# A change to a kernel

A Trainium2 kernel in raw Bass. Each change is traced through the code before it is run; then its result is given, and at the end why.

## The inputs

From the reference program:

~~~python
D_MODEL = 2048
BATCH = 1
SEQ = 256
DEPTH = 1
GLA_HEADS = 4
GLA_DK = 256
GLA_DV = 512
GLA_GATE_RANK = 16
GLA_GATE_TEMP = 16.0
GLA_CHUNK = 64
DSA_HEADS = 16
DSA_HEAD_DIM = 128
IDX_HEADS = 16
IDX_DIM = 64
DSA_TOPK = 256
DSA_QBLOCK = 128
MEM_LEN = 256
XATTN_HEADS = 4
XATTN_HEAD_DIM = D_MODEL // XATTN_HEADS
PEER_HEADS = 8
PEER_NKEYS = 128
PEER_NEXPERTS = PEER_NKEYS * PEER_NKEYS
PEER_KEY_DIM = 256
PEER_HALF = PEER_KEY_DIM // 2
PEER_TOPK = 16
PEER_BLOCK = 64
ROPE_THETA = 10000.0
RMS_EPS = 1e-6
IN_WIDTHS = (
    GLA_HEADS * GLA_DK,
    GLA_HEADS * GLA_DK,
    GLA_HEADS * GLA_DV,
    GLA_HEADS * GLA_DV,
    GLA_GATE_RANK,
    DSA_HEADS * DSA_HEAD_DIM,
    DSA_HEAD_DIM,
    DSA_HEAD_DIM,
    IDX_HEADS * IDX_DIM,
    IDX_DIM,
    IDX_HEADS,
    D_MODEL,
    D_MODEL,
)
IN_DIM = sum(IN_WIDTHS)
kernel_name = "hybrid_gla_dsa_peer_block"
_drawn_inputs = setup_inputs
def setup_inputs(seed: int = 0) -> dict:
    key = jax.random.key(seed)
    ks = jax.random.split(key, 24)
    f32 = jnp.float32
    D = D_MODEL
    L = DEPTH
    def nrm(k, shape, scale):
        return jax.random.normal(k, shape, f32) * scale
    def gain(k, shape):
        return 1.0 + 0.02 * jax.random.normal(k, shape, f32)
    return {
        "x": nrm(ks[0], (BATCH, SEQ, D), 1.0),
        "mem": nrm(ks[1], (BATCH, MEM_LEN, D), 1.0),
        "positions": jnp.broadcast_to(jnp.arange(SEQ, dtype=jnp.int32), (BATCH, SEQ)),
        "norm_mix_g": gain(ks[2], (L, D)),
        "w_in": nrm(ks[3], (L, D, IN_DIM), D ** -0.5),
        "gla_gate_w2": nrm(ks[4], (L, GLA_GATE_RANK, GLA_HEADS * GLA_DK), GLA_GATE_RANK ** -0.5),
        "gla_gate_b": nrm(ks[5], (L, GLA_HEADS * GLA_DK), 0.1),
        "gla_head_norm_g": gain(ks[6], (L, GLA_HEADS, GLA_DV)),
        "w_proj_gla": nrm(ks[7], (L, GLA_HEADS * GLA_DV, D), (GLA_HEADS * GLA_DV) ** -0.5),
        "w_proj_dsa": nrm(ks[8], (L, DSA_HEADS * DSA_HEAD_DIM, D), (DSA_HEADS * DSA_HEAD_DIM) ** -0.5),
        "w_out": nrm(ks[9], (L, D, D), D ** -0.5),
        "norm_x_g": gain(ks[10], (L, D)),
        "norm_mem_g": gain(ks[11], (L, D)),
        "w_xq": nrm(ks[12], (L, D, XATTN_HEADS * XATTN_HEAD_DIM), D ** -0.5),
        "w_xk": nrm(ks[13], (L, D, XATTN_HEADS * XATTN_HEAD_DIM), D ** -0.5),
        "w_xv": nrm(ks[14], (L, D, XATTN_HEADS * XATTN_HEAD_DIM), D ** -0.5),
        "w_xo": nrm(ks[15], (L, XATTN_HEADS * XATTN_HEAD_DIM, D), (XATTN_HEADS * XATTN_HEAD_DIM) ** -0.5),
        "norm_ffn_g": gain(ks[16], (L, D)),
        "peer_wq": nrm(ks[17], (L, D, PEER_HEADS * PEER_KEY_DIM), D ** -0.5),
        "peer_sub_keys": nrm(ks[18], (L, PEER_HEADS, 2, PEER_NKEYS, PEER_HALF), PEER_HALF ** -0.5),
        "peer_u": nrm(ks[19], (L, PEER_NEXPERTS, D), D ** -0.5),
        "peer_v": nrm(ks[20], (L, PEER_NEXPERTS, D), 0.5),
        "norm_final_g": gain(ks[21], (D,)),
    }
def setup_inputs(seed=0):
    import zlib
    import numpy as np
    out = dict(_drawn_inputs(seed))
    spreads = {}
    factors = {'gla_head_norm_g': 2.787,
     'norm_x_g': 4.819,
     'norm_mem_g': 3.886,
     'norm_final_g': 7.622,
     'norm_ffn_g': 5.867}
    for name, (base, spread) in spreads.items():
        noise = np.random.default_rng([zlib.crc32(name.encode()), seed]).standard_normal(out[name].shape)
        drawn = base * np.exp(spread * noise) if base else spread * noise
        out[name] = jnp.asarray(drawn.astype(out[name].dtype))
    for name, factor in factors.items():
        out[name] = (out[name] * factor).astype(out[name].dtype)
    return out
~~~

## The kernel

This version passes the check below. Parts that the changes do not touch are left out, as marked.

~~~python
from contextlib import ExitStack, contextmanager
import numpy as np
import concourse.bass as bass
from concourse import mybir
F32 = mybir.dt.float32
F32R = mybir.dt.float32r
I32 = mybir.dt.int32
U32 = mybir.dt.uint32
ALU = mybir.AluOpType
ACT = mybir.ActivationFunctionType
AX = mybir.AxisListType
P = 128
T = 256
TT = T // P
D = 2048
KT = D // P
CH = 256
UQ = 4
UK = KT // UQ
EPS = 1e-6
GLA_H, DK, DV, RANK = 4, 256, 512, 16
GATE_TEMP = 16.0
DSA_H, DH, IDX_H, IDX_D = 16, 128, 16, 64
TOPK = min(256, T // 4)
XH, XD = 4, D // 4
PEER_H, NKEYS, PTOP = 8, 128, 16
GROUPS = TT * PEER_H
# ... lines 28 to 34 stand in the diff
LATE_ROWS = 2 * PTOP * len(LATE)
LATE_STEP = 24
THIRD_TILE = 32
UNIT = 4
UNITS = T // UNIT
# ... lines 40 to 46 stand in the diff
                  ("d_q", DSA_H * DH), ("d_k", DH), ("d_v", DH), ("i_q", IDX_H * IDX_D), ("i_k", IDX_D), ("i_w", IDX_H),
                  ("gate_a", D), ("gate_b", D)):
    COL[_name] = _at
    _at += _w
IN_DIM = _at
IQ = 0
DQ = IQ + 2
GB = DQ + 4
GL = GB + 8
GA = GL + 12
XK = GA + 8
WO = XK + 4
XV = WO + 4
XQ = XV + 4
XO = XQ + 4
PQ = XO + 4
END = PQ + 4
LEVELS = (64, 32, 16, 8, 4, 2, 1)
C_IDENT = 0
C_MASK = P
C_COLS = C_MASK + P * len(LEVELS)
C_IOTA = C_COLS + 8
C_END = C_IOTA + NKEYS
INV_D, SGN_D, INV_I, SGN_I, EPSC = range(C_COLS, C_COLS + 5)
G_MIX, G_X, G_MEM, G_FFN, G_HEAD, G_BIAS, G_ROWS = 0, 16, 32, 48, 64, 80, 88
TWO_PI_1 = 6.28125
TWO_PI_2 = 0.00193500518798828125
TWO_PI_3 = 2 * np.pi - TWO_PI_1 - TWO_PI_2
ROUND = 1.5 * 2.0 ** 23
PI = 3.1415925
HIDDEN = -1.0e38
TAKEN = -3.0e38
NEG = -1.0e30
def constants():
    c = np.zeros((P, C_END), np.float32)
    c[:, C_IDENT:C_IDENT + P] = np.eye(P, dtype=np.float32)
    j, i = np.arange(P)[:, None], np.arange(P)[None, :]
    for n, m in enumerate(LEVELS):
        c[:, C_MASK + n * P:C_MASK + (n + 1) * P] = (j // (2 * m) == i // (2 * m)) & (j % (2 * m) < m) & (i % (2 * m) >= m)
    for d, inv, sgn in ((DH, INV_D, SGN_D), (IDX_D, INV_I, SGN_I)):
        freq = np.float32(10000.0) ** (-np.arange(0, d, 2, dtype=np.float32) / np.float32(d))
        k = np.arange(P) % d
        c[:, inv] = freq[k % (d // 2)]
        c[:, sgn] = np.where(k < d // 2, -1.0, 1.0)
    c[:, EPSC] = EPS
    c[:, C_IOTA:] = np.arange(NKEYS, dtype=np.float32)
    return c
class Chain:
    def __init__(self, eng, sem, apart):
        self.eng, self.sem, self.apart, self.base, self.n = eng, sem, apart, 0, 0
    def __call__(self, *steps):
        for ins in steps:
            ins.then_inc(self.sem, 1)
            self.n += 1
        self.apart(self.sem, self.base + self.n)
    @contextmanager
    def loop(self, lo, hi, per):
        start = self.base + self.n
        with self.eng.Fori(lo, hi) as i:
            self.base, self.n = i * per + (start - lo * per), 0
            yield i
            assert self.n == per, f"the body has {self.n} chained steps, not {per}"
        self.base, self.n = start + (hi - lo) * per, 0
class Apart:
    def __init__(self, eng, met):
        self.eng, self.met, self.value = eng, met, eng.alloc_register("wait_value")
    def __call__(self, sem, value):
        if isinstance(value, int):
            wait(self.eng, sem, value)
        else:
            self.eng.reg_mov(self.value, value)
            self.eng.wait_ge(self.met, 1)
            self.eng.wait_ge(sem, self.value)
def wait(eng, sem, value):
    if not isinstance(value, int) or value > 0:
        eng.wait_ge(sem, value)
def hybrid_block(nc, a):
    ctx = ExitStack()
    sems = {}
    def sem(name):
        if name not in sems:
            sems[name] = ctx.enter_context(nc.semaphore(name))
        return sems[name]
    base = (nc.sbuf_base + 63) // 64 * 64
    K = 1024
    def sb(name, shape, at, dt=F32):
        return nc.alloc_sbuf_tensor_at("b_" + name, [P] + list(shape), dt, offset=base + int(at))[:]
    RAW, HI, LO, ACTV, ATTN, HT, SCR, MRG, WRK, SML = (0, 32 * K, 48 * K, 64 * K, 96 * K, 128 * K, 144 * K, 160 * K,
                                                       176 * K, 192 * K)
    raw = sb("raw", [2 * UQ, UK, CH], RAW)
    w_hi = sb("w_hi", [UQ, UK, CH], HI, F32R)
    w_lo = sb("w_lo", [UQ, UK, CH], LO, F32R)
    act_hi = sb("act_hi", [KT, T], ACTV, F32R)
    act_lo = sb("act_lo", [KT, T], ACTV + 16 * K, F32R)
    att_hi = sb("att_hi", [KT, T], ATTN, F32R)
    att_lo = sb("att_lo", [KT, T], ATTN + 16 * K, F32R)
    hT = sb("hT", [KT, T], HT)
    scr = sb("scr", [KT, T], SCR)
    merged = sb("merged", [KT, T], MRG)
    xN = sb("xN", [TT, D], MRG)
    kcT = sb("kcT", [KT, T], MRG)
    vcN = sb("vcN", [TT, D], WRK)
    memN = sb("memN", [TT, D], SCR)
    memT = sb("memT", [KT, T], WRK)
    SMALLW = 3 * P + IDX_H + RANK
    ROWS = DH + IDX_H + RANK
    small_w = sb("small_w", [KT, SMALLW], ATTN)
    cos_d, sin_d, cos_i, sin_i = (sb(n, [T], WRK + k * K) for k, n in enumerate(("cos_d", "sin_d", "cos_i", "sin_i")))
    kiT = sb("kiT", [T], WRK + 4 * K)
    kdT = sb("kdT", [T], WRK + 5 * K)
    vdN = sb("vdN", [TT, DH], WRK + 6 * K)
    score = sb("score", [3 * P], WRK + 7 * K)
    sel_work = sb("sel_work", [3 * P], WRK + 8.5 * K)
    keep = sb("keep", [3 * P], WRK + 10 * K)
    relu = sb("relu", [2, 3 * P], WRK + 11.5 * K)
    idx_w = sb("idx_w", [TT, IDX_H], WRK + 14.5 * K)
    top8 = sb("top8", [8], WRK + 14.75 * K)
    pos_i = sb("pos_i", [T], WRK + 7 * K, I32)
    pos_f = sb("pos_f", [T], WRK + 8 * K)
    angle = sb("angle", [T], WRK + 9 * K)
    turns = sb("turns", [T], WRK + 10 * K)
    qbuf = sb("qbuf", [2, 2, T], SCR)
    swap = sb("swap", [2, T], SCR + 4 * K)
    rot = sb("rot", [2, T], SCR + 6 * K)
    probs = sb("probs", [4, 3, P], SCR + 8 * K)
    cum = sb("cum", [2 * GLA_H, T], WRK)
    attn = sb("attn", [3, P], WRK + 8 * K)
    decay = [sb(f"decay{n}", [2, T], WRK + (9.5 + 2 * n) * K) for n in range(2)]
    osq = sb("osq", [4, T], WRK + 9.5 * K)
    gz = sb("gz", [8, T], SCR)
    ge = sb("ge", [8, T], SCR + 8 * K)
    qg = sb("qg", [2, T], SCR)
    kg = sb("kg", [2, T], SCR + 2 * K)
    onorm = sb("onorm", [4, T], SCR)
    vg = sb("vg", [TT, DV], SCR + 4 * K)
    swish = sb("swish", [4, T], SCR + 8 * K)
    zlev = [sb("zlev0", [2, T], SCR + 12 * K), sb("zlev1", [2, T], SCR + 14 * K), sb("zlev2", [2, T], WRK + 13.5 * K)]
    qx = sb("qx", [2, 4, T], SCR)
    px = sb("px", [2, TT, T], SCR + 8 * K)
    pxT = sb("pxT", [2, TT, T], SCR + 12 * K)
    hN = sb("hN", [TT, D], WRK)
    xnN = sb("xnN", [TT, D], HT)
    skN = sb("skN", [2 * PEER_H, P], MRG)
    skT = sb("skT", [2 * PEER_H, P], MRG + 8 * K)
    qp = sb("qp", [2, 2, T], MRG)
    sims = sb("sims", [GROUPS, 2, NKEYS], SCR)
    R = MRG + 4 * K
    sc2 = sb("sc2", [2, NKEYS], R + K)
    cand = sb("cand", [PTOP, PTOP], R + 2 * K)
    cand2 = sb("cand2", [PTOP, PTOP], R + 3 * K)
    u_ring = sb("u_ring", [RING, D], ACTV)
    u_first = sb("u_first", [RING // 2, D], RAW)
    spread = sb("spread", [TT, NKEYS, P], RAW)
# ... lines 200 to 206 stand in the diff
    e_lo = sb("e_lo", [2, BATCH, T], MRG + 8 * K, F32R)
    v_raw = [sb(f"v_raw{n}", [D], at) for n, at in enumerate((HT, WRK + 8 * K, RAW + 72 * K))]
    v_hi = sb("v_hi", [2, VCOLS], SCR, F32R)
    v_lo = [sb(f"v_lo{n}", [VCOLS], at, F32R) for n, at in enumerate((SCR + 8 * K, SCR + 12 * K, WRK, WRK + 4 * K))]
    gfin = sb("gfin", [D], HT)
    consts = sb("consts", [C_END], SML)
    s1 = SML + 4 * ((C_END + 7) // 8 * 8)
    ones = sb("ones", [T], s1)
    gains = sb("gains", [G_ROWS], s1 + K)
    g_low = sb("g_low", [T], s1 + K + 384)
    rstd = sb("rstd", [T], s1 + 2 * K + 384)
    masked = sb("masked", [TT, P], s1 + 3 * K + 384)
    sg = sb("sg", [2, 2, T], s1 + 4 * K + 384)
    low_rows = sb("low_rows", [TT, RANK], s1 + 5 * K + 384)
    gain_rows = sb("gain_rows", [P], s1 + 4 * K + 384)
    w2 = sb("w2", [GLA_H * DK], WRK + 11.5 * K)
    isel_all = sb("isel_all", [2, GROUPS * PTOP], s1 + 4 * K + 384)
    w_all = sb("w_all", [GROUPS * PTOP], s1 + 6 * K + 384)
    turned = sb("turned", [3, T], SML + 4 * C_MASK)
    onehot = sb("onehot", [PTOP, PTOP], s1)
    idx_all = sb("idx_all", [GROUPS * PTOP], s1 + K + 384, U32)
    gates_all = sb("gates_all", [GROUPS * PTOP], s1 + 2 * K + 384)
    s0 = s1 + 3 * K + 384
    tv = sb("tv", [2, PTOP], s0)
    ti = sb("ti", [2, PTOP], s0 + 128, U32)
    tif = sb("tif", [2, PTOP], s0 + 256)
    cv = sb("cv", [PTOP], s0 + 384)
    ci = sb("ci", [PTOP], s0 + 448, U32)
    cpart = sb("cpart", [2, PTOP], s0 + 512, U32)
    cpartf = sb("cpartf", [2, PTOP], s0 + 640)
    s2 = s1 + 8 * K + 384
    negmax = sb("negmax", [8], s2)
    psums = sb("psums", [8], s2 + 32)
    prec = sb("prec", [8], s2 + 64)
    gsum = sb("gsum", [8], s2 + 96)
    stat = sb("stat", [8], s2 + 128)
    egate = sb("egate", [PTOP], s2 + 160)
    dots = sb("dots", [PTOP], s2 + 224)
    gelu = sb("gelu", [PTOP], s2 + 288)
    assert base + s2 + 352 <= nc.sbuf_usable_end
    ident = consts[:, C_IDENT:C_IDENT + P]
    def const(n):
        return consts[:, n:n + 1]
    def mask(n):
        return consts[:, C_MASK + n * P:C_MASK + (n + 1) * P]
    bank = [nc.alloc_psum_tensor(f"bank{n}", [P, 512], F32)[:] for n in range(8)]
    proj = [bank[c].rearrange("p (n t) -> p n t", n=2) for c in range(2)]
    w_landed = [sem(f"w_landed{s}") for s in range(2 * UQ)]
    w_high = sem("w_high")
    w_split = sem("w_split")
    units_used = sem("units_used")
    bank_free = [sem(f"bank_free{c}") for c in range(2)]
    def unit(p, c, q=0):
        return 8 * p + 4 * c + q
    def halves(x, m):
        return x.rearrange("p a (n s m) -> p (a n) s m", s=2, m=m)
    def load_pair(sp, apart, p, sources):
        for c, (w, col) in enumerate(sources):
            rows = w.rearrange("(q k p) n -> q p k n", q=UQ, p=P)
            for q in range(UQ):
                apart(w_split, unit(p, c, q) - 2 * UQ + 1)
                sp.dma_start(raw[:, UQ * c + q], rows[q][:, :, bass.ds(col, CH)]).then_inc(w_landed[UQ * c + q], 16)
    def split_high(act, p, c):
        for q in range(UQ):
            act.wait_ge(w_landed[UQ * c + q], p * 16 + 16)
            wait(act, units_used, unit(p, c, q) - UQ + 1)
            act.activation(w_hi[:, q], raw[:, UQ * c + q], ACT.Copy).then_inc(w_high, 1)
    def split_low(dve, p, c):
        for q in range(UQ):
            dve.wait_ge(w_high, unit(p, c, q) + 1)
            dve.tensor_tensor(w_lo[:, q], raw[:, UQ * c + q], w_hi[:, q].bitcast(F32), ALU.subtract).then_inc(w_split, 1)
    def multiply(pe, p, c, hi, lo, tokens_out=False, operand=None):
        wait(pe, bank_free[c], p)
        for q in range(UQ):
            pe.wait_ge(w_split, unit(p, c, q) + 1)
            if operand is not None:
                operand_ready(pe, operand, q + 1)
            for n in range(2):
                for k in range(UK):
# ... lines 286 to 298 left out
        evac(p, 0)
        if not last:
            split(eng, p + 1, 0)
        evac(p, 1)
    def nothing(p, c):
        pass
    NORMS = {"x": (0, 0), "mem": (2, 2), "h2": (6, 2), "h3": (10, 2)}
    OPERANDS = ("x", "mem", "merged", "h2", "h3")
    BY_BOTH = ("x", "h3")
    LOW_BY_POOL = {"x": (3,), "mem": (0, 1, 2, 3), "merged": (3,), "h2": (0, 1, 2, 3), "h3": (3,)}
    def nth(names, tag, per=1):
        return list(names).index(tag) * per
    def squares(eng, tag, src, quarters, on_activation=True):
        for q in quarters:
            k = slice(4 * q, 4 * q + 4)
            if on_activation:
                eng.activation(scr[:, k], src[:, k], ACT.Square).then_inc(sem("squares_activation"), 1)
            else:
                eng.tensor_tensor(scr[:, k], src[:, k], src[:, k], ALU.mult).then_inc(sem("squares_vector"), 1)
    def sum_tiles(dve, tag):
        act_before, dve_before = NORMS[tag]
        dve.wait_ge(sem("squares_activation"), act_before + (2 if tag in BY_BOTH else 4))
        if tag in BY_BOTH:
            dve.wait_ge(sem("squares_vector"), dve_before + 2)
        dve.tensor_reduce(rstd, scr.rearrange("p k t -> p t k"), AX.X, ALU.add).then_inc(sem("tile_sums"), 1)
    def norm_sum(pe, tag):
        pe.wait_ge(sem("tile_sums"), nth(NORMS, tag) + 1)
        pe.matmul(bank[6][:, 0:T], ones[:, 0:P], rstd, start=True, stop=True).then_inc(sem("norm_sums"), 1)
    def norm_root(act, tag):
        act.wait_ge(sem("norm_sums"), nth(NORMS, tag) + 1)
        act.activation(rstd, bank[6][:, 0:T], ACT.Sqrt, scale=1.0 / D, bias=const(EPSC)).then_inc(sem("norm_root"), 1)
    def norm_scale(dve, link, tag, src, row, quarters=range(4)):
        for q in quarters:
            if q == 0:
                dve.wait_ge(sem("norm_root"), nth(NORMS, tag) + 1)
                link(dve.reciprocal(rstd, rstd))
            for k in range(4 * q, 4 * q + 4):
                ins = dve.scalar_tensor_tensor(out=scr[:, k], in0=src[:, k], scalar=gains[:, row + k:row + k + 1], in1=rstd,
                                               op0=ALU.mult, op1=ALU.mult)
            ins.then_inc(sem("normed"), 1)
    def normed(eng, tag, quarters=4):
        eng.wait_ge(sem("normed"), nth(NORMS, tag, 4) + quarters)
    def operand_high(act, tag, src, hi):
        for q in range(4):
            if tag in NORMS:
                normed(act, tag, q + 1)
            act.activation(hi[:, 4 * q:4 * q + 4], src[:, 4 * q:4 * q + 4], ACT.Copy).then_inc(sem("operand_high"), 1)
    def lows_before(tag, pool):
        return sum((q in by) == pool for t, by in LOW_BY_POOL.items() if OPERANDS.index(t) < OPERANDS.index(tag)
                   for q in range(4))
    def operand_low(eng, tag, src, hi, lo, pool=False, quarters=range(4)):
        for q in quarters:
            if (q in LOW_BY_POOL[tag]) == pool:
                eng.wait_ge(sem("operand_high"), nth(OPERANDS, tag, 4) + q + 1)
                s = slice(4 * q, 4 * q + 4)
                eng.tensor_tensor(lo[:, s], src[:, s], hi[:, s].bitcast(F32), ALU.subtract
                                  ).then_inc(sem("operand_low_pool" if pool else "operand_low"), 1)
    def operand_ready(eng, tag, quarters=4):
        for pool in (False, True):
            n = sum((q in LOW_BY_POOL[tag]) == pool for q in range(quarters))
            if n:
                eng.wait_ge(sem("operand_low_pool" if pool else "operand_low"), lows_before(tag, pool) + n)
    TURNED = ("x", "mem")
    def turn_in(pe, tag, src, steps=range(8)):
        before = nth(TURNED, tag, 8)
        for j in steps:
            wait(pe, sem("copied_in"), before + j - 3 if j > 3 else 0)
            for k in range(2):
                for t in range(TT):
                    mm = pe.transpose(bank[2 + j % 4][:, k * T + t * P:k * T + (t + 1) * P],
                                      src[:, t, (2 * j + k) * P:(2 * j + k + 1) * P], ident)
            mm.then_inc(sem("turned_in"), 1)
    def copy_in(act, tag, dst, steps=range(8)):
        before = nth(TURNED, tag, 8)
        for j in steps:
            act.wait_ge(sem("turned_in"), before + j + 1)
            act.activation(dst[:, 2 * j:2 * j + 2], bank[2 + j % 4].rearrange("p (k t) -> p k t", k=2),
                           ACT.Copy).then_inc(sem("copied_in"), 1)
    def row_tile(k, first=False):
# ... lines 378 to 388 stand in the diff
        if maker == "pool":
            return pool
        return [u for u in range(UNITS) if u not in pool]
    def value_place(j):
        return j % 2 if j < THIRD_TILE else (j - THIRD_TILE + 2) % 3
    def value_landed(j):
        return v_landed[value_place(j)], 16 * [value_place(i) for i in range(j + 1)].count(value_place(j))
    def raw_half(n):
        return v_raw[value_place(n // 2)][:, n % 2 * VCOLS:(n % 2 + 1) * VCOLS]
    def weights_of(b, x):
        return x[:, b % 2].rearrange("p i (a t) -> p i a t", a=TT), spread[:, :, b * BATCH:(b + 1) * BATCH].rearrange(
            "p a i t -> p i a t")
    def late_at(n):
        span = STEPS - 2 * PER_BATCH - LATE_STEP - 4
        return [m for m in range(LATE_ROWS) if LATE_STEP + span * m // LATE_ROWS == n]
    def over(eng, lo, hi, body):
        if hi - lo == 1:
            body(lo)
        else:
            with eng.Fori(lo, hi) as i:
                body(i)
    FIRST_DQ, LAST_DQ = 2 * DQ, 2 * GB - 1
    def chunk_in(s, lo, hi):
        return not isinstance(s, int) or lo <= s <= hi
    u_landed = [sem(f"u_landed{s}") for s in range(RING)]
    v_landed = [sem(f"v_landed{s}") for s in range(3)]
    w_in = a["w_in"][0]
    def square(name):
        return a[name][0]
    block = ctx.enter_context(nc.Block())
    @block.sync
    def _(sp):
        apart = Apart(sp, w_split)
        for half in range(2):
            d = slice(half * D // 2, (half + 1) * D // 2)
            sp.dma_start(xN[:, :, d], a["x"][0, :, d].rearrange("(t p) d -> p t d", p=P)).then_inc(sem(f"x_landed{half}"), 16)
        sp.wait_ge(sem("x_landed1"), 16)
        for dst, name, w in ((0, "i_k", IDX_D), (IDX_D, "i_k", IDX_D), (P, "d_k", DH), (2 * P, "d_v", DH), (3 * P, "i_w", IDX_H),
                             (3 * P + IDX_H, "g_low", RANK)):
            sp.dma_start(small_w[:, :, dst:dst + w],
                         w_in[:, COL[name]:COL[name] + w].rearrange("(k p) n -> p k n", p=P)).then_inc(sem("small_landed"), 16)
        for i in range(2):
            load_pair(sp, apart, IQ + i, [(w_in, COL["i_q"] + (2 * i + c) * CH) for c in range(2)])
        def stream(first, lo, hi, w, col=0):
            with sp.Fori(lo, hi) as i:
                load_pair(sp, apart, first + i, [(w, i * 2 * CH + col + c * CH) for c in range(2)])
        def gated(first, gate, w):
            with sp.Fori(0, 4) as i:
                load_pair(sp, apart, i * 2 + first, [(w_in, i * 2 * CH + COL[gate] + c * CH) for c in range(2)])
                load_pair(sp, apart, i * 2 + first + 1, [(w, i * 2 * CH + c * CH) for c in range(2)])
        stream(DQ, 0, 4, w_in, COL["d_q"])
        gated(GB, "gate_b", square("w_proj_dsa"))
        with sp.Fori(0, GLA_H) as h:
            load_pair(sp, apart, h * 3 + GL, [(w_in, h * DK + COL[n]) for n in ("g_q", "g_k")])
            load_pair(sp, apart, h * 3 + GL + 1, [(w_in, h * DV + COL["g_v"] + c * CH) for c in range(2)])
            load_pair(sp, apart, h * 3 + GL + 2, [(w_in, h * DV + COL["g_r"] + c * CH) for c in range(2)])
        gated(GA, "gate_a", square("w_proj_gla"))
        for first, name in ((XK, "w_xk"), (WO, "w_out"), (XV, "w_xv"), (XQ, "w_xq"), (XO, "w_xo"), (PQ, "peer_wq")):
            stream(first, 0, 4, square(name))
        sp.wait_ge(sem("dotted"), PEER_H * PTOP)
        sp.wait_ge(sem("seeded"), 1)
        v_rows = a["peer_v"][0]
        for j in range(NKEYS):
            if j == THIRD_TILE:
                sp.wait_ge(sem("e_split"), 2 * THIRD_TILE // PER_BATCH)
            elif j >= 2:
                sp.wait_ge(sem("v_split"), 2 * (j - (2 if j < THIRD_TILE else 3)) + 2)
            sp.dma_start(v_raw[value_place(j)], v_rows[j * P:(j + 1) * P]).then_inc(value_landed(j)[0], 16)
        sp.wait_ge(sem("v_split"), 2 * NKEYS)
        sp.dma_start(gfin, a["norm_final_g"].partition_broadcast(P)).then_inc(sem("final_gain_landed"), 16)
        for t in range(TT):
            for n in range(4):
                sp.wait_ge(sem("out_ready"), 4 * t + n + 1)
                sp.dma_start(a["out"][0, t * P:(t + 1) * P, n * 512:(n + 1) * 512], hN[:, t, n * 512:(n + 1) * 512]
                             ).then_inc(sem("out_stored"), 16)
        sp.wait_ge(sem("out_stored"), 16 * TT * 4)
    @block.gpsimd
    def _(pool):
        apart = Apart(pool, sem("keep_ready"))
        def drop_hidden(out, in_, fill, done):
            pool.affine_select(out=out[:, 0:P], in_=in_[:, 0:P], compare_op=ALU.is_ge, fill=fill, base=0,
                               pattern=[[-1, P]], channel_multiplier=1)
            pool.affine_select(out=out[:, P:3 * P], in_=in_[:, P:3 * P], compare_op=ALU.is_ge, fill=fill, base=P,
                               pattern=[[-1, T]], channel_multiplier=1).then_inc(done, 1)
        operand_low(pool, "x", scr, act_hi, act_lo, pool=True)
        pool.wait_ge(sem("idx_added"), IDX_H)
        drop_hidden(sel_work, score, HIDDEN, sem("hidden_dropped"))
        pool.wait_ge(sem("selected"), 1)
        drop_hidden(keep, score, 0.0, sem("keep_ready"))
        pool.wait_ge(sem("gla_operand"), GLA_H)
        pool.dma_start(memN, a["mem"][0].rearrange("(t p) d -> p t d", p=P)).then_inc(sem("mem_landed"), 16)
        operand_low(pool, "mem", scr, act_hi, act_lo, pool=True)
        operand_low(pool, "merged", merged, att_hi, att_lo, pool=True)
        operand_low(pool, "h2", scr, att_hi, att_lo, pool=True)
        pool.wait_ge(sem("cross_scored"), XH)
        pool.dma_start(skN, a["peer_sub_keys"][0].rearrange("h s n d -> n (h s) d")).then_inc(sem("keys_landed"), 16)
        operand_low(pool, "h3", scr, att_hi, att_lo, pool=True)
        normed(pool, "h3")
        pool.wait_ge(sem("h_rows"), 8)
        for t in range(TT):
            pool.dma_start(xnN[:, t], a["norm_ffn_g"][0].partition_broadcast(P)).then_inc(sem("ffn_gain_landed"), 16)
        u_rows = a["peer_u"][0]
        def gather_rows(g):
            pool.wait_ge(sem("routed"), g + 1)
            for k in range(PTOP):
                at = g * PTOP + k
                if at == 0:
                    pool.wait_ge(units_used, unit(PQ, 0))
                if at == RING // 2:
                    pool.wait_ge(w_split, unit(END, 0))
                if at == RING + RING // 2:
                    pool.wait_ge(units_used, unit(END, 0))
                if at >= RING:
                    pool.wait_ge(sem("dotted"), at - RING + 1)
                pool.indirect_dma_start(row_tile(k, g == 0), None, u_rows,
                                        bass.IndirectOffsetOnAxis(ap=idx_all[:, at:at + 1], axis=0)
                                        ).then_inc(u_landed[k % RING], 16)
        def pool_cols():
            pool.wait_ge(sem("tables_turned"), 3)
            for u in cols_of("pool"):
                pool.wait_ge(sem("unit_spread"), max(UNITS // 2, u - COLS + 1))
                for k in range(UNIT):
                    at = UNIT * u + k
                    ins = pool.tensor_scalar(col_at(u)[:, k], consts[:, C_IOTA:], turned[:, 1, at:at + 1], None, ALU.is_equal)
                ins.then_inc(sem("cols_by_pool"), 1)
        gather_rows(0)
        pool.wait_ge(sem("sims_ready"), PEER_H)
        for g in range(1, EARLY):
            gather_rows(g)
        pool.wait_ge(sem("routed"), GROUPS)
        pool_cols()
        pool.wait_ge(sem("e_split"), 4)
        for m in range(LATE_ROWS):
            g, kind, k = LATE[m // (2 * PTOP)], m // PTOP % 2, m % PTOP
            if m >= 2:
                pool.wait_ge(sem("late_used"), m - 1)
            pool.indirect_dma_start(late_row[m % 2], None, (u_rows, a["peer_v"][0])[kind],
                                    bass.IndirectOffsetOnAxis(ap=idx_all[:, g * PTOP + k:g * PTOP + k + 1], axis=0)
                                    ).then_inc(sem(f"late_landed{m % 2}"), 16)
    @block.scalar
    def _(act):
        act.dma_start(consts, a["consts"]).then_inc(sem("consts_landed"), 16)
        for dst, src in ((gain_rows[G_MIX:G_X], a["norm_mix_g"][0].rearrange("(k p) -> k p", p=P)),
                         (gain_rows[G_X:G_MEM], a["norm_x_g"][0].rearrange("(k p) -> k p", p=P)),
                         (gain_rows[G_MEM:G_FFN], a["norm_mem_g"][0].rearrange("(k p) -> k p", p=P)),
                         (gain_rows[G_FFN:G_HEAD], a["norm_ffn_g"][0].rearrange("(k p) -> k p", p=P)),
# ... lines 535 to 779 left out
            if not last:
                split_high(act, p + 1, 0)
            evac(p, 1)
            for c in range(2):
                act.wait_ge(sem("peer_scored"), i * 2 + c + 1)
                view = bank[2 + c].rearrange("p (s t n) -> p s t n", s=2, t=TT)
                for t in range(TT):
                    dst = sims[:, bass.ds(i * 2 + (t * PEER_H + c), 1)].rearrange("p g s n -> p (g s) n")
                    ins = act.activation(dst, view[:, :, t], ACT.Copy)
                ins.then_inc(sem("sims_ready"), 1)
        act.wait_ge(sem("keys_ready"), 4)
        def gate_exp(g):
            act.wait_ge(sem("cands_ready"), g + 1)
            act.activation(egate, cv, ACT.Exp, bias=stat[:, 4:5], accum_out=stat[:, 5:6]).then_inc(sem("gate_exped"), 1)
        def copy_unit(u):
            act.wait_ge(sem("unit_spread"), u + 1)
            t, at = divmod(UNIT * u, P)
            act.activation(spread[:, t, :, at:at + UNIT].rearrange("p i t -> p t i"),
                           bank[u % 2].rearrange("p (t i) -> p t i", t=UNIT), ACT.Copy).then_inc(sem("spread_copied"), 1)
        apart_hot = Chain(act, sem("hot_step"), Apart(act, sem("consts_landed")))
        def distance(out, table, u):
            for k in range(UNIT):
                at = UNIT * u + k
                ins = act.activation(out[:, k], consts[:, C_IOTA:], ACT.Abs, scale=-1.0, bias=turned[:, table, at:at + 1])
            return ins
        def make_cols(u):
            apart_hot(distance(col_at(u), 1, u))
            act.activation(col_at(u), col_at(u), ACT.Relu, scale=-1.0, bias=1.0).then_inc(sem("cols_by_act"), 1)
        def mark_unit(u):
            row = row_at(u)
            if u >= MADE_AHEAD:
                wait(act, sem("unit_spread"), u - ROWS_HELD + 1)
            apart_hot(distance(row, 0, u), distance(col_at(u), 1, u))
            act.activation(col_at(u), col_at(u), ACT.Relu, scale=-1.0, bias=1.0).then_inc(sem("cols_by_act"), 1)
            apart_hot(act.activation(row, row, ACT.Relu, scale=-1.0, bias=1.0))
        def make_unit(u):
            row = row_at(u)
            if u >= MADE_AHEAD:
                mark_unit(u)
            for k in range(UNIT):
                at = UNIT * u + k
                ins = act.activation(row[:, k], row[:, k], ACT.Copy, scale=turned[:, 2, at:at + 1])
            ins.then_inc(sem("rows_by_act"), 1)
            if u > 0:
                copy_unit(u - 1)
        def turn_over(n, tables):
            act.wait_ge(sem("tables_in_bank"), n + 1)
            lo, hi = tables
            at = slice(0, P) if n < 2 else slice(P, T)
            act.activation(turned[:, lo:hi, at], bank[0][:, 0:(hi - lo) * P].rearrange("p (n t) -> p n t", n=hi - lo), ACT.Copy
                           ).then_inc(sem("tables_turned"), 1)
            act.wait_ge(sem("tables_turned"), n + 1)
        def expert_gelu(g):
            act.wait_ge(sem("dotted"), g * PTOP + PTOP)
            wait(act, sem("weights_ready"), g)
            act.activation(gelu, dots, ACT.Gelu_apprx_tanh).then_inc(sem("gelu_ready"), 1)
        def value_high(n):
            act.wait_ge(*value_landed(n // 2))
            if n >= 2:
                act.wait_ge(sem("v_high_used"), n - 1)
                act.wait_ge(sem("v_split"), n - 1)
            act.activation(v_hi[:, n % 2], raw_half(n), ACT.Copy).then_inc(sem("v_high"), 1)
        def weights_high(b):
            if b >= 2:
                act.wait_ge(sem("v_used"), PER_BATCH * (b - 1))
            hi, w = weights_of(b, e_hi)
            act.activation(hi, w, ACT.Copy).then_inc(sem("e_high"), 1)
        peer_pair(PQ, 0)
        peer_pair(PQ + 1, 1)
        gate_exp(0)
        peer_pair(PQ + 2, 2)
        gate_exp(1)
        peer_pair(PQ + 3, 3, last=True)
        expert_gelu(0)
        gate_exp(2)
        gate_exp(3)
        for g in range(1, 8):
            expert_gelu(g)
            gate_exp(g + 3)
# ... lines 859 to 867 stand in the diff
            if g > 7:
                expert_gelu(g)
                gate_exp(g + 3)
# ... lines 871 to 877 stand in the diff
        turn_over(2, (0, 2))
        act.wait_ge(sem("routed"), GROUPS)
        for u in range(UNITS // 2, UNITS // 2 + KEPT):
            make_cols(u)
        expert_gelu(EARLY - 1)
        turn_over(3, (2, 3))
        mine = [u for u in cols_of("act") if u >= UNITS // 2 + KEPT]
        for u in range(UNITS // 2, UNITS):
            ahead = u + COLS - 2
            if ahead in mine:
                act.wait_ge(sem("unit_spread"), max(UNITS // 2, ahead - COLS + 1))
                make_cols(ahead)
            copy_unit(u)
        act.wait_ge(sem("spread_copied"), UNITS)
        for n in range(STEPS):
            value_high(n)
            if n == 1:
                weights_high(0)
            if n % PER_BATCH == 2 and n // PER_BATCH + 1 < NKEYS // BATCH:
                weights_high(n // PER_BATCH + 1)
            for m in late_at(n - 2):
                if m % (2 * PTOP) == PTOP - 1:
                    act.wait_ge(sem("late_used"), m + 1)
                    act.activation(gelu, dots, ACT.Gelu_apprx_tanh).then_inc(sem("gelu_ready"), 1)
        for n in (0, 1, 4, 5, 2, 3, 6):
            act.wait_ge(sem("v_used"), 2 * NKEYS - 1 + n % 4 // 2)
            ins = act.activation(hN[:, n // 4, n % 4 * 512:(n % 4 + 1) * 512], bank[n], ACT.Square, accum_out=gsum[:, n:n + 1])
        ins.then_inc(sem("out_squares"), 1)
        act.wait_ge(sem("out_summed"), 1)
        act.activation(stat[:, 6:8], stat[:, 6:8], ACT.Sqrt, scale=1.0 / D, bias=const(EPSC)).then_inc(sem("out_root"), 1)
    @block.tensor
    def _(pe):
        pe.wait_ge(sem("consts_landed"), 16)
        for half in range(2):
            pe.wait_ge(sem(f"x_landed{half}"), 16)
            turn_in(pe, "x", xN, range(4 * half, 4 * half + 4))
        pe.wait_ge(sem("gains_landed"), 16 * 7)
        pe.transpose(bank[7][:, 0:G_ROWS], gain_rows[0:G_ROWS], ident[0:G_ROWS, 0:G_ROWS]).then_inc(sem("gains_turned"), 1)
        pe.wait_ge(sem("ones_ready"), 1)
        norm_sum(pe, "x")
        pe.wait_ge(sem("small_landed"), 16 * 6)
        pe.wait_ge(sem("copied_in"), 8)
        pe.wait_ge(sem("gains_ready"), 1)
        def small(out, lhs, rhs):
            for k in range(KT):
                normed(pe, "x", k // 4 + 1)
                mm = pe.matmul(out, lhs(k), rhs(k), start=(k == 0), stop=(k == KT - 1))
            return mm
        small(bank[2][:, 0:T], lambda k: small_w[:, k, 0:P], lambda k: scr[:, k]).then_inc(sem("small_done"), 1)
        small(bank[3][:, 0:T], lambda k: small_w[:, k, P:2 * P], lambda k: scr[:, k]).then_inc(sem("small_done"), 1)
        for t in range(TT):
            mm = small(bank[4][:, t * ROWS:(t + 1) * ROWS], lambda k: scr[:, k, t * P:(t + 1) * P],
                       lambda k: small_w[:, k, 2 * P:])
        mm.then_inc(sem("small_done"), 1)
        operand_ready(pe, "x")
        def index_scores(s):
            if s == 0:
                pe.wait_ge(sem("small_roped"), 2)
                pe.wait_ge(sem("small_copied"), 1)
                for t in range(TT):
                    mm = pe.transpose(bank[7][0:RANK, t * P:(t + 1) * P], low_rows[:, t], ident)
                mm.then_inc(sem("low_turned"), 1)
            pe.wait_ge(sem("roped"), s + 1)
            for h in range(4 * s, 4 * s + 4):
                wait(pe, sem("idx_relued"), h - 3)
                c, n, x = s % 2, h // 2 % 2, slice(IDX_D * (h % 2), IDX_D * (h % 2 + 1))
                b = bank[2 + h % 4]
                pe.matmul(b[:, 0:P], qbuf[x, c, n, 0:P], kiT[x, 0:P], start=True, stop=True)
                pe.matmul(b[:, P:3 * P], qbuf[x, c, n, P:T], kiT[x], start=True, stop=True).then_inc(sem("idx_scored"), 1)
        def dsa_logits(j, par):
            if isinstance(j, int) and j < 2:
                pe.wait_ge(sem("low_copied"), 1)
                pe.wait_ge(sem("idx_relued"), IDX_H)
            pe.wait_ge(sem("roped"), j + (FIRST_DQ + 1))
            for hh in range(2):
                q, b = qbuf[:, par, hh], bank[2 + 2 * par + hh]
                pe.matmul(b[:, 0:P], q[:, 0:P], kdT[:, 0:P], start=True, stop=True)
                pe.matmul(b[:, P:3 * P], q[:, P:T], kdT, start=True, stop=True).then_inc(sem("dsa_logits"), 1)
        def dsa_turn(j, par):
# ... lines 957 to 1136 left out
        def peer_pair(i):
# ... lines 1138 to 1141 left out
            for c in range(2):
                pe.wait_ge(bank_free[c], i + PQ + 1)
                wait(pe, sem("sims_ready"), i * 2 + c - 1)
                for s in range(2):
                    for t in range(TT):
                        o = (s * TT + t) * NKEYS
                        mm = pe.matmul(bank[2 + c][:, o:o + NKEYS], qp[:, c, s, t * P:(t + 1) * P],
# ... lines 1149 to 1159 left out
        def spread_unit(u):
# ... lines 1161 to 1167 left out
            if u < UNITS // 2:
                pe.wait_ge(sem("rows_by_act"), u + 1)
            else:
                pe.wait_ge(sem("rows_by_vector"), u + 1 - UNITS // 2)
            for k in range(UNIT):
                mm = pe.matmul(bank[u % 2][:, k * P:(k + 1) * P], col_at(u)[:, k], row_at(u)[:, k], start=True, stop=True)
            mm.then_inc(sem("unit_spread"), 1)
# ... lines 1175 to 1196 left out
        seed(range(2, 8)).then_inc(sem("seeded"), 1)
# ... lines 1198 to 1201 left out
        for u in range(UNITS // 2):
            spread_unit(u)
        pe.wait_ge(sem("routed"), GROUPS)
        turn_tables(2, (isel_all[:, 0], isel_all[:, 1]), 1, UNITS // 2)
        pe.wait_ge(sem("weights_ready"), EARLY)
        turn_tables(3, (w_all,), 1, UNITS // 2)
        for u in range(UNITS // 2, UNITS):
            spread_unit(u)
        pe.wait_ge(sem("spread_copied"), UNITS)
        seed(range(2)).then_inc(sem("seeded"), 1)
        with pe.Fori(0, NKEYS // (2 * BATCH) - 1) as b:
# ... lines 1213 to 1216 left out
        values(NKEYS // (2 * BATCH) - 1, last=True)
    @block.vector
    def _(dve):
# ... lines 1220 to 1525 left out
        def route(g):
# ... lines 1527 to 1542 left out
            dve.scalar_tensor_tensor(out=idx_all[:, at], in0=isel_all[:, 0, at], scalar=float(NKEYS), in1=isel_all[:, 1, at],
# ... lines 1544 to 1557 left out
        def mark_rows(u):
            dve.wait_ge(sem("unit_spread"), max(UNITS // 2, u - ROWS_HELD + 1))
            for k in range(UNIT):
                at = UNIT * u + k
                ins = dve.tensor_scalar(row_hot[:, u % ROWS_HELD, k], consts[:, C_IOTA:], turned[:, 0, at:at + 1],
                                        turned[:, 2, at:at + 1], ALU.is_equal, ALU.mult)
            ins.then_inc(sem("rows_by_vector"), 1)
        def value_low(n):
            dve.wait_ge(sem("v_high"), n + 1)
            if n == 2:
                dve.wait_ge(sem("seeded"), 2)
# ... lines 1569 to 1575 left out
        def late_step(m):
            g, kind, k = LATE[m // (2 * PTOP)], m // PTOP % 2, m % PTOP
# ... lines 1578 to 1611 left out
        for g in range(1, EARLY - 1):
# ... lines 1613 to 1615 left out
            if g == EARLY - 2:
                for late in range(g + 4, GROUPS):
# ... lines 1618 to 1621 left out
        for u in range(UNITS // 2, UNITS):
            mark_rows(u)
        for n in range(STEPS):
# ... lines 1625 to 1627 left out
            if n % PER_BATCH == 3 and n // PER_BATCH + 1 < NKEYS // BATCH:
# ... lines 1629 to 1631 left out
        dve.wait_ge(sem("v_used"), 2 * NKEYS)
# ... lines 1633 to 1662 left out
~~~

## The check

Each version is built for the chip and then run in the instruction-level simulator with its race detector on. The run must end, and the outputs must be finite and agree with the reference within bounds. A version can fail by a data race, a semaphore race, a deadlock, NaN or inf, wrong values, a read of memory that it has not written, or a refusal by the build. The simulator fills memory that was never written with NaN and refuses most reads of bytes that still belong to an earlier tile.

## Change 1, to the kernel above

~~~diff
--- before.py
+++ after.py
@@ -28,7 +28,7 @@
 RING = 8
 BATCH = 4
 VCOLS = D // 2
-LATE = tuple(range(GROUPS - 3, GROUPS))
+LATE = tuple(range(GROUPS - 4, GROUPS))
 EARLY = LATE[0]
 STEPS = 2 * NKEYS
 PER_BATCH = 2 * BATCH
@@ -40,7 +40,7 @@
 KEPT = 8
 COLS = 6
 ROWS_HELD = 2
-MADE_AHEAD = 4
+MADE_AHEAD = 7
 COL = {}
 _at = 0
 for _name, _w in (("g_q", GLA_H * DK), ("g_k", GLA_H * DK), ("g_v", GLA_H * DV), ("g_r", GLA_H * DV), ("g_low", RANK),
@@ -200,7 +200,9 @@
     late_row = [sb(f"late_row{n}", [D], RAW + n * 64 * K) for n in range(2)]
     late_sum = sb("late_sum", [D], RAW + 8 * K)
     row_hot = sb("row_hot", [ROWS_HELD, UNIT, NKEYS], MRG)
-    row_ahead = sb("row_ahead", [MADE_AHEAD, UNIT, NKEYS], SCR)
+    row_ahead = [sb(f"row_ahead{n}", [UNIT, NKEYS], SCR + n * 2 * K if n < 4 else WRK + (4 + 2 * (n - 4)) * K)
+                 for n in range(MADE_AHEAD)]
+    col_ahead = [sb(f"col_ahead{n}", [UNIT, NKEYS], WRK + (10 + 2 * n) * K) for n in range(3)]
     col_ring = sb("col_ring", [COLS, UNIT, NKEYS], MRG + 4 * K)
     col_kept = sb("col_kept", [KEPT, UNIT, NKEYS], SCR)
     e_hi = sb("e_hi", [2, BATCH, T], MRG, F32R)
@@ -378,11 +380,13 @@
         return u_first[:, k - RING // 2] if first and RING // 2 <= k < RING else u_ring[:, k % RING]
     def col_at(u):
         first = UNITS // 2
+        if 4 <= u < MADE_AHEAD:
+            return col_ahead[u - 4]
         if u < first:
             return col_ring[:, 2 + u % (COLS - 2)]
         return col_kept[:, u - first] if u < first + KEPT else col_ring[:, (u - first - KEPT) % COLS]
     def row_at(u):
-        return row_ahead[:, u] if u < MADE_AHEAD else row_hot[:, u % ROWS_HELD]
+        return row_ahead[u] if u < MADE_AHEAD else row_hot[:, u % ROWS_HELD]
     def cols_of(maker):
         rest = range(UNITS // 2 + KEPT, UNITS)
         pool = [u for u in rest if (u - UNITS // 2) % 4 != 3]
@@ -859,9 +863,11 @@
             if g == 4:
                 act.wait_ge(sem("routed"), PEER_H)
                 turn_over(0, (0, 2))
-            if g in (5, 6):
-                mark_unit(2 * (g - 5))
-                mark_unit(2 * (g - 5) + 1)
+            if g == 4:
+                act.wait_ge(sem("seeded"), 1)
+            if g in (4, 5, 6):
+                for u in range(2 * (g - 4), 2 * (g - 4) + 2 + g // 6):
+                    mark_unit(u)
         turn_over(1, (2, 3))
         made = 0
         for g in range(7, EARLY - 1):
@@ -871,7 +877,7 @@
             if g == EARLY - 2:
                 for late in range(g + 4, GROUPS):
                     gate_exp(late)
-            for u in range(made, min(made + (MADE_AHEAD + 4 if g == 7 else 6), UNITS // 2)):
+            for u in range(made, min(made + (MADE_AHEAD + 4 if g == 7 else 7), UNITS // 2)):
                 make_unit(u)
                 made = u + 1
         copy_unit(UNITS // 2 - 1)
~~~

### Trace

1. The diff, hunk by hunk.
 - `LATE` grows from three groups to four. With `GROUPS` = 16 it is 12..15, so `EARLY` = 12 and `LATE_ROWS` = 2*16*4 = 128.
 - `MADE_AHEAD` goes from 4 to 7.
 - `row_ahead` becomes a list of seven 2 KiB tiles: four in SCR, three at WRK+4K, +6K, +8K. New `col_ahead`: three 2 KiB tiles at WRK+10K, +12K, +14K.
 - `col_at` sends units 4..6 to `col_ahead`; `row_at` indexes the list.
 - Activation marks units 0..6 in groups 4, 5 and 6 after a new wait on `seeded` >= 1.
 - The make loop takes 11 units at g == 7, then 7 per group.

2. Group counts with `EARLY` = 12. The gate exponentials run 0..3 first, then g+3 for g = 1..7 gives 4..10. For g = 8..10 they give 11..13, and at g == `EARLY - 2` = 10 the late range is `range(14, 16)`. Every group 0..15 appears once. `expert_gelu` runs 0, 1..7, 8..10, then `expert_gelu(EARLY - 1)` = 11. Gathers cover 0 and 1..11. This closes by the loop bounds.

3. Late schedule. `span` = 256 - 16 - 24 - 4 = 212. Row m = 0 lands at step 24, m = 64 at 130, m = 127 at 24 + 210 = 234. Activation's gelu triggers at m%32 == 15, that is m = 15, 47, 79 and 111, four times. Pool issues row m once `late_used` reaches m-1, with two buffers alternating. The counts agree with four late groups. The body of `late_step` is left out.

4. Unit counts. Marks: g=4 covers 0,1; g=5 covers 2,3; g=6 covers `range(4, 7)`, since g // 6 = 1. Makes: at g=7 0..10, at g=8 11..17, at g=9 18..24, at g=10 25..31. The end is `UNITS // 2` = 32, so `copy_unit(31)` closes it. No unit is skipped.

5. Slot reuse after unit 6. `mark_unit(7)` waits `unit_spread` >= 7-2+1 = 6 and writes `row_hot[:, 1]` and `col_ring[:, 2 + 3]`. The last user of that column slot is unit 3, already spread at count 6. Unit 8 waits for 7 and writes column slot 2, last used by unit 0. Unit 11 uses slot 5, last used by 7, and waits for 10. Could the wait at unit 7 starve? Rows of 0..6 are made first, and each `make_unit(u)` copies unit u-1, so PE can reach unit 5. The first lines of `spread_unit` are left out; nothing printed makes a cycle.

6. SCR placement. `sims` is 16 groups of 1 KiB; `row_ahead` 0..3 occupy SCR+0..8K, the sims of groups 0..7. The line `act.wait_ge(sem("routed"), PEER_H)` comes before the first mark, so those sims have been consumed if routing reads its own group. The detailed body of `route` is left out, but the old tiles sat at the same bytes behind the same wait. The new marks at g == 4 follow that wait too.

7. WRK placement against `hN`. `hN` is [2, 2048] at WRK, 16 KiB. By the final stage's pairing `hN[:, n // 4, n % 4 * 512...]` with `bank[n]`, banks 0 and 1 match WRK+0..4K and banks 2..7 match WRK+4K..16K. `seed(range(2, 8))` increments `seeded` to 1, and the new tiles begin at WRK+4K. The bytes still needed by `seed(range(2))` are not touched. Does the new wait deadlock? The first seed is called on PE ahead of the spread loop and ahead of lines 1198-1201; its body is left out. SP already waits for the same count with no return signal from Activation's marks, and nothing printed blocks PE on a mark before the seed. This suspicion stays closed on the printed lines.

8. WRK placement against the value tiles. `v_raw` is `(HT, WRK + 8 * K, RAW + 72 * K)`, each [2048] fp32 = 8 KiB. So `v_raw[1]` spans WRK+8K..16K. It contains `row_ahead[6]` (WRK+8K..10K) and all of `col_ahead` (WRK+10K..16K). Who writes `v_raw[1]`, and when?
 SP runs `sp.wait_ge(sem("dotted"), PEER_H * PTOP)`, which is 128, then `sp.wait_ge(sem("seeded"), 1)`. Then j = 0 goes to place 0. For j = 1, `value_place(1)` = 1, and neither `if j == THIRD_TILE` nor `elif j >= 2` applies. The DMA into WRK+8K..16K is therefore issued with no further wait.

9. When are the new tiles live? Activation writes unit 6's row and the columns of 4..6 in iteration g = 6, after `expert_gelu(6)` waits `dotted` >= 112. They are next needed after `expert_gelu(7)`, which itself waits `dotted` >= 128, and after `turn_over(1, (2, 3))`. Only in the make loop at g == 7 is `row_ahead[6]` read and rewritten by `act.activation(row[:, k], row[:, k], ACT.Copy, scale=...)`. PE reads `col_at(4)`..`col_at(6)` only after `rows_by_act` >= 5..7. So every use by PE, and the scaling of row 6, comes after the dotted count that releases the SP DMA.

10. Is there any edge from those uses to the DMA? SP waits for no `unit_spread`, `rows_by_act` or `cols_by_act` before j = 1. `v_split` is first tested at j = 2, and PE's spread waits test no `v_landed` in the printed lines. Even if one did, unit 4's column would already be overwritten. The Trainium skill's DMA page says that the ordering a kernel author has is the completion semaphore, and different queues give none. No order exists between the DMA write and PE's reads of `col_ahead`, or Activation's read and write of `row_ahead[6]`. Before the change, units 4..6 used `row_hot` and `col_ring` in MRG, and WRK+8K..16K was free for that early load.

11. Other overlaps. `row_ahead[4]` and `[5]` are at WRK+4K..8K. The tile `v_lo` at WRK+4K is written in the value steps, and Activation's `value_high` starts after `spread_copied` reaches `UNITS`, so those two are clear. `v_raw[0]` at HT does not meet the new tiles.

12. Weighing. The counts, the column ring, the hN seed and the late schedule close. The fault is the early prefetch of value tile 1 over live tiles, released by `dotted` = 128 on every schedule and never ordered with the spread of units 4..6. Wrong weights would follow too, but the race detector meets the unordered accesses first. The forecast is a data race in SBUF.

Verdict before the run: it fails with a data race (chance of passing: 4 in 100).

### Result

The version failed with a data race.

~~~text
RaceCondition: Single-core race (core 0)
WRITE(b_v_raw1_135) without proper synchronization with prior op WRITE(b_col_ahead0_127) which is Activation instruction #923, but this WRITE is only synchronized with Activation instructions through #915. The current op is SDMA packets on HWDGE queue of SP (qSPDynamicHW) engines 0,1,2,3,4,5,6,7,8,9,10,11,12,13,14,15 (#473 on engine 0).
Prior Instruction I-5153 : ACT Activation out=[dt.float32@b_col_ahead0_127_set+384:[[512, 128], [1, 128]]] in=[dt.float32@b_consts_143_set+1032:[[1160, 128], [1, 128]], dt.float32@b_turned_155_set+275:[[768, 128], [1, 1]], -1, 0] func=ActivationFunctionType.Abs  update:S[hot_step]++1
Current Instruction I-1455 :  SP DMACopy out=[dt.float32@b_v_raw1_135_set:[[2048, 128], [1, 2048]]] in=[dt.float32@in_peer_v_set+262144:[[2048, 128], [1, 2048]]] queue=qSPDynamicHW mode=Copy oob_is_err=True cce_op=AluOpType.bypass single_packet=False ant_dge_precooked=True  update:S[v_landed1]+=16
~~~

## Trying a fix

Steps 8 to 10 found it. The current WRITE is SP's j = 1 load into `v_raw1`, with `v_landed1`; the prior WRITE is Activation instruction #923 into `col_ahead0`, unit 4's column. SP is synchronized through #915 only, so it needs `unit_spread` >= 7 before that load.

~~~diff
--- before.py
+++ after.py
@@ -454,5 +454,7 @@
         v_rows = a["peer_v"][0]
         for j in range(NKEYS):
-            if j == THIRD_TILE:
+            if j == 1:
+                sp.wait_ge(sem("unit_spread"), MADE_AHEAD)
+            elif j == THIRD_TILE:
                 sp.wait_ge(sem("e_split"), 2 * THIRD_TILE // PER_BATCH)
             elif j >= 2:
~~~

At `unit_spread` >= 7 PE has finished units 0..6, which come after Activation's marks and its scaling of row 6, so `v_raw1` meets no live tile. The spread loop needs no value tile in its printed lines, so a deadlock is unlikely. The first value steps come after all spreads, which keeps `v_lo` clear. What remains is a second fault in the left-out lines, above all for four late groups or the tiles over `hN`. Chance of passing: 84 in 100.

The patched version deadlocked.

~~~text
DeadlockException: Deadlock detected!
simulate(): machine quiescent with 15 timeline(s) still parked — deadlock:
  Core 0: DVE waits for an instruction of its own.
  The program has branches, so an instruction said to be still to come may never run.
  Core 0: DVE is stuck at I-19770 (TensorScalarPtr, kernel.py:1599): e_split (Sem131) is 7 and must be >= 8. DVE I-19775 (TensorTensor, kernel.py:1583) would add 1, but comes 3 instructions after this wait, on the same engine; 24 more instructions would add to it.
  Core 0: PL is stuck at I-2711 (RegisterMove, just before kernel.py:531): late_used (Sem154) is 16 and must be >= 17. DVE I-19770 (TensorScalarPtr, kernel.py:1599) would add 1, but DVE is stuck at it; 111 more instructions would add to it.
  Core 0: SP is stuck at I-1508 (DMACopy, kernel.py:462): v_split (Sem130) is 51 and must be >= 52. DVE I-19773 (TensorTe
~~~

### A second try, on top of the first

The run shows no race between `v_raw1` and `col_ahead0` any more; that cause held, and a deadlock which the first fault hid now shows. DVE waits for its own `e_split` 8 with 7 reached; Pool's `late_used` of 16 puts it at m = 16, the first value row, which likely starts `late_sum` at RAW+8K, over experts 16..31 of `spread`. Those need eight batches; the eighth is due at n = 51. The longer `LATE` made `LATE_ROWS` 128, so row 16 falls at 24 + 212*16//128 = 50; with 96 it was 59. SP's `v_split` of 51 agrees. The repair must put row 16 after step 51. `LATE_STEP` = 28 gives span 208 and step 54, whatever the order within a step; dropping the wait would overwrite live weights.

~~~diff
--- before.py
+++ after.py
@@ -34,5 +34,5 @@
 PER_BATCH = 2 * BATCH
 LATE_ROWS = 2 * PTOP * len(LATE)
-LATE_STEP = 24
+LATE_STEP = 28
 THIRD_TILE = 32
 UNIT = 4
~~~

Row 16 at step 54 follows the eighth batch at 51. Rows 15, 47, 79 and 111 fall at 52, 104, 156 and 208 and their successors two steps later, where Activation also issues the gelu, so that handshake closes. Row 127 stays at 234. SP's wait at j = 32 asks for the same `e_split` 8. A left-out assumption about three late groups, or a race in the late tail, could still show. Chance of passing: 80 in 100.

The patched version passed the check.

The runs confirm that both stops are gone, in the simulator only, not on a chip. The patch cures both faults and gives up the early load of value tile 1 and four steps of late-row lead. "must put row 16 after step 51" is too strong: the order within step 51 is left out, and making the eighth batch earlier is another place to mend. That `late_sum` is the wait's reason stays a guess at left-out lines. The `late_used` count of 16 puts Vector at row 16; Pool itself is stuck at m = 18, whose wait asks for 17.

## Why change 1 failed

The rule for the first fault: a load over bytes that another engine's instructions use needs a wait that covers their last use. By the Trainium skill's DMA page, DMA engines do not wait on semaphores; the issuing sequencer waits before dispatch. In SP's loop the `v_split` wait begins at `j >= 2`, so the first fill of place 1 had only the waits for `dotted` and `seeded`, and neither covers the uses of the new tiles. Before change 1, units 4..6 lived in MRG and nothing live lay under that load.

The rule for the second fault: an engine cannot wait for a count that only its own later instructions supply. Vector makes the batches of weights and runs the late rows in one order, so the first value row has to come after the eighth batch. Three late groups kept them eight steps apart, 59 against 51; four put the row first.

A chip could be harmed by the missing order too: value rows could replace columns before TensorE reads them (not run). The wait for a later instruction of the same engine would hang a chip as well.

The trace in hindsight. Steps 8 to 10 decided the first run. The reported partner is Activation's marking write of unit 4's column, which step 9 dated correctly to g = 6 but step 10 did not list.

Step 9 is false in "Only in the make loop at g == 7 is `row_ahead[6]` read and rewritten": `mark_unit(6)` at g == 6 already does so with `act.activation(row, row, ACT.Relu, scale=-1.0, bias=1.0)`.

Step 3 computed the late schedule rightly for rows 0, 64 and 127, but did not set row 16, the first value row, against the `e_split` count. Step 12 is therefore false where it says that the late schedule closes. The body of `late_step` is left out, so the wait itself could not be read there; the batch steps and the row's step could be counted.

Steps 5, 6 and 7 leaned on left-out bodies (`spread_unit`, `route`, `seed`). The patched version keeps these tiles and the `seeded` wait and passes, which settles their doubts in the simulator. It runs the late rows from step 28.

To carry over. When a change moves scratch tiles under a buffer that another queue prefetches, list the waits in front of the first load into each ring slot. Check that they cover both the last read of the new tiles and the writes that fill them. When a change lengthens a list that is spread over fixed steps, recompute the step of each item that waits on a count, and compare it with the step at which the same engine supplies that count.
